# A change to a kernel

A Trainium2 kernel in Tile. Each change is traced through the code before it is run; then its result is given, and at the end why.

## The inputs

From the reference program:

~~~python
D_MODEL = 1024
BATCH = 1
SEQ = 1024
DEPTH = 1
DEC_BATCH = 1
DEC_SEQ = 64
PAST_LEN = 512
CHUNK = 64
D_MIX = D_MODEL
D_A = 3 * D_MIX // 8
D_B = D_MIX // 4
D_C = D_MIX - D_A - D_B
HGRN_HEAD = 64
HGRN_HEADS = D_A // HGRN_HEAD
HGRN_BLOCK = 16
S5_GROUP = 16
S5_GROUPS = D_B // S5_GROUP
S5_STATE = 64
LRU_BLOCK = 64
LRU_HEADS = D_C // LRU_BLOCK
CONV_W = 4
LRU_C = 8.0
D_FF = -(-8 * D_MODEL // (3 * 256)) * 256
D_IN = 4 * D_A + D_B + 2 * D_C
EPS = 1e-6
kernel_name = "hymba_hgrn2_s5_rglru_stream_step"
F32 = jnp.float32
_first_inputs = setup_inputs
_narrow_inputs = setup_inputs
~~~

The reference program's inputs, by name, type and shape:

~~~text
x_prompt: float32 [1, 1024, 1024]
x_sample: float32 [1, 64, 1024]
state_hgrn: float32 [1, 1, 6, 64, 64]
state_s5_re: float32 [1, 1, 16, 64]
state_s5_im: float32 [1, 1, 16, 64]
state_rglru: float32 [1, 1, 384]
cache_conv: float32 [1, 1, 3, 384]
norm_mix: float32 [1, 1024]
w_in: float32 [1, 1024, 2560]
hgrn_lb: float32 [1, 384]
hgrn_norm: float32 [1, 384]
s5_lam_re: float32 [1, 16, 64]
s5_lam_im: float32 [1, 16, 64]
s5_log_dt: float32 [1, 16]
s5_b_re: float32 [1, 16, 64, 16]
s5_b_im: float32 [1, 16, 64, 16]
s5_c_re: float32 [1, 16, 16, 64]
s5_c_im: float32 [1, 16, 16, 64]
s5_d: float32 [1, 256]
s5_w_glu: float32 [1, 256, 256]
s5_b_glu: float32 [1, 256]
s5_norm: float32 [1, 256]
lru_conv_w: float32 [1, 4, 384]
lru_conv_b: float32 [1, 384]
lru_wa: float32 [1, 6, 64, 64]
lru_ba: float32 [1, 384]
lru_wx: float32 [1, 6, 64, 64]
lru_bx: float32 [1, 384]
lru_lam: float32 [1, 384]
lru_norm: float32 [1, 384]
w_out: float32 [1, 1024, 1024]
norm_ffn: float32 [1, 1024]
w_ffn_gate: float32 [1, 1024, 2816]
w_ffn_up: float32 [1, 1024, 2816]
w_ffn_down: float32 [1, 2816, 1024]
norm_final: float32 [1024]
~~~

## The kernel

This version passes the check below. Parts that the changes do not touch are left out, as marked.

~~~python
import math
from contextlib import ExitStack
import concourse.bass as bass
import concourse.tile as tile
from concourse import mybir
from concourse._compat import with_exitstack
from concourse.masks import make_identity
F32 = mybir.dt.float32
F32R = mybir.dt.float32r
BF16 = mybir.dt.bfloat16
I32 = mybir.dt.int32
AF = mybir.ActivationFunctionType
OP = mybir.AluOpType
PSUM = bass.MemoryType.PSUM
D = 1024
NK = 8
SEQ = 1024
DEC = 64
DA, DB, DC = 384, 256, 384
DIN = 2560
DFF = 2816
EPS = 1e-6
TMAX = 384
NCOL = 137
NSLOT = 138
SAMP = 129
GELU_S = math.sqrt(2.0 / math.pi)
RSQRT_SEED = float(0x5F3759DF)
TINY = 1e-30
WPRIO = 400
E_MAX = 1e19
GELU_C = 0.044715
GROUPS = [
# ... lines 34 to 38 left out
def trunk(ctx: ExitStack, tc: tile.TileContext, I: dict, O: list):
    nc = tc.nc
    V, A, G, PE = nc.vector, nc.scalar, nc.gpsimd, nc.tensor
    tt = V.tensor_tensor
    ts = V.tensor_scalar
    stt = V.scalar_tensor_tensor
    (y_p, y_s, hg_p, sr_p, si_p, lru_p, cv_p, hg_s, sr_s, si_s, lru_s, cv_s) = O
    def mm(out, lhsT, rhs, start=True, stop=True, **kw):
        PE.matmul(out, lhsT, rhs, start=start, stop=stop, **kw)
    const = ctx.enter_context(tc.tile_pool(name="const", bufs=1))
    wp = ctx.enter_context(tc.tile_pool(name="wp", bufs=3))
    xin = ctx.enter_context(tc.tile_pool(name="xin", bufs=3))
    dram = ctx.enter_context(tc.tile_pool(name="dram", bufs=2, space=bass.MemoryType.DRAM))
    big = ctx.enter_context(tc.tile_pool(name="big", bufs=6))
    ident = const.tile([128, 128], F32, name="ident")
    make_identity(nc, ident)
    eps = const.tile([128, 1], F32, name="eps")
    V.memset(eps, EPS)
    ones_d = const.tile([128, 128], F32, name="ones_d")
    V.memset(ones_d, 1.0 / D)
    tiny = const.tile([128, 1], F32, name="tiny")
    V.memset(tiny, TINY)
    cols = const.tile([128, 128], F32, name="cols")
    COL = {}
    small = const.tile([128, 16], F32, name="small")
    def col(name, i, n=1):
        c = COL[name] + i
        return cols[:, c:c + n]
    def x_src(grp):
        for s0, n, kind in grp["segs"]:
            for o in range(0, n, 128):
                w = min(128, n - o)
                src = I["x_prompt"][0] if kind == "p" else I["x_sample"][0]
                r0 = grp["tok"] + s0 + o if kind == "p" else o
                yield s0 + o, w, src[r0:r0 + w, :]
    def y_dst(grp):
        for s0, n, kind in grp["segs"]:
            for o in range(0, n, 128):
                w = min(128, n - o)
                dst = y_p[0] if kind == "p" else y_s[0]
                r0 = grp["tok"] + s0 + o if kind == "p" else o
                yield s0 + o, w, dst[r0:r0 + w, :]
    def weights(src, r0, nk, c0):
        with tc.high_priority(offset=WPRIO):
            return weights_(src, r0, nk, c0)
    def weights_(src, r0, nk, c0):
        parts = []
        for h0 in range(0, nk, 4):
            n = min(4, nk - h0)
            raw = wp.tile([128, 4, 128], F32, tag="raw", name="raw", bufs=4)
            hi = wp.tile([128, 4, 128], F32R, tag="whi", name="whi", bufs=4)
            lo = wp.tile([128, 4, 128], F32R, tag="wlo", name="wlo", bufs=4)
# ... lines 91 to 98 left out
    def dense(out, parts, acts):
        n = len(parts)
        for k in range(n):
            wh, wl = parts[k]
            ah, al = acts(k)
            mm(out, wh, ah, start=(k == 0), stop=False)
            mm(out, wh, al, start=False, stop=False)
            mm(out, wl, ah, start=False, stop=(k == n - 1))
    chain = [None]
    NOSYNC = mybir.DependencyInfo(mybir.DependencyClass.NoSync, mybir.DependencyReason.DATA)
    def act(out, in_, func, **kw):
        ins = A.activation(out, in_, func, **kw).ins
        if chain[0] is not None:
            tc.add_manual_dep(ins, chain[0].name, NOSYNC, reason="table order")
        chain[0] = ins
    def newton_rsqrt(y, x, t):
        ts(y.bitcast(I32), x.bitcast(I32), -0.5, RSQRT_SEED, op0=OP.mult, op1=OP.add)
        for _ in range(3):
            tt(t, y, y, op=OP.mult)
            stt(t, t, -0.5, x, op0=OP.mult, op1=OP.mult)
            stt(y, t, 1.5, y, op0=OP.add, op1=OP.mult)
    x1, x2, mhl, sums = {}, {}, {}, {}
    def bigtile(name, dt=F32R):
        return big.tile([128, NK, TMAX], dt, tag="big", name=name)
    def mixsplit(gi, tiles):
        T = GROUPS[gi]["T"]
        mh, ml = mhl[gi] = tiles
        for k in range(NK):
            A.copy(mh[:, k, :T], mix[gi][:, k, :T])
            tt(ml[:, k, :T], mix[gi][:, k, :T], mh[:, k, :T].bitcast(F32), op=OP.subtract)
    def outproj(gi, pool, xpool, xtag, pst, psd):
        grp = GROUPS[gi]
        T = grp["T"]
        mh, ml = mhl[gi]
        xs = []
        for off, n, src in x_src(grp):
            x = xin.tile([128, D], F32, tag="x", name="x")
            nc.sync.dma_start(x[:n], src)
            xs.append((off, n, x))
        sacc = pool.tile([128, TMAX], F32, tag="sacc", name="sacc")
        sums[gi] = (sacc, pst, xpool, xtag)
        for dm in range(NK):
            parts = weights(I["w_out"][0], 0, NK, 128 * dm)
            pt = pst()
            for off, n, x in xs:
                PE.transpose(pt[:, off:off + n], x[:n, dm * 128:(dm + 1) * 128], ident[:n, :n])
            xT = xpool.tile([128, TMAX], F32, tag=xtag, name="xT", bufs=2)
            A.copy(xT[:, :T], pt[:, :T])
            o = psd()
            dense(o[:, :T], parts, lambda k: (mh[:, k, :T], ml[:, k, :T]))
            xo = x1[gi][:, dm, :T]
            tt(xo, o[:, :T], xT[:, :T], op=OP.add)
            if dm == 0:
                A.activation(sacc[:, :T], xo, AF.Square)
            else:
                A.activation(xT[:, :T], xo, AF.Square)
                tt(sacc[:, :T], sacc[:, :T], xT[:, :T], op=OP.add)
            yield
    def norm2(gi):
        T = GROUPS[gi]["T"]
        sacc, pst, pool, tag = sums[gi]
        pn = pst()
        mm(pn[:, :T], ones_d, sacc[:, :T])
        ms = pool.tile([128, TMAX], F32, tag=tag, name="ms", bufs=2)
        ts(ms[:, :T], pn[:, :T], EPS, None, op0=OP.add)
        nt = pool.tile([128, TMAX], F32, tag=tag, name="nt", bufs=2)
        newton_rsqrt(sacc[:, :T], ms[:, :T], nt[:, :T])
    def x2prep(gi, pool, tiles):
        T = GROUPS[gi]["T"]
        sacc = sums[gi][0]
        xh, xl = x2[gi] = tiles
        for k in range(NK):
            t_ = pool.tile([128, TMAX], F32, tag="xT", name="xT", bufs=2)
            stt(t_[:, :T], x1[gi][:, k, :T], col("nf", k), sacc[:, :T], op0=OP.mult, op1=OP.mult)
            A.copy(xh[:, k, :T], t_[:, :T])
            tt(xl[:, k, :T], t_[:, :T], xh[:, k, :T].bitcast(F32), op=OP.subtract)
    with ExitStack() as ph1:
        p1 = ph1.enter_context(tc.tile_pool(name="p1", bufs=1))
        ps = ph1.enter_context(tc.tile_pool(name="ps", bufs=1, space=PSUM))
        def ps_mm():
            return ps.tile([128, 512], F32, tag="mm", name="mm", bufs=3)
        def ps_mx():
            return ps.tile([128, 512], F32, tag="mx", name="mx", bufs=2)
        def ps_A():
            return ps.tile([128, 2, 512], F32, tag="pA", name="pA", bufs=1)
        rows = p1.tile([128, 128], F32, tag="rows", name="rows")
        nrow = 8
        ldt = p1.tile([8, 2], F32, tag="ldt", name="ldt")
        nc.scalar.dma_start(ldt, I["s5_log_dt"].rearrange("a (j q) -> (a j) q", q=2))
        V.tensor_copy(rows[0:8, :].rearrange("r (q p) -> r q p", q=2),
                      ldt[:, :, None].to_broadcast([8, 2, 64]))
        COL["dt"] = 0
        flat = [
            ("nm", I["norm_mix"].rearrange("a (r c) -> (a r) c", c=128), 8),
            ("lb", I["hgrn_lb"].rearrange("a (r c) -> (a r) c", c=128), 3),
            ("hn", I["hgrn_norm"].rearrange("a (r c) -> (a r) c", c=128), 3),
            ("s5d", I["s5_d"].rearrange("a (r c) -> (a r) c", c=128), 2),
            ("s5b", I["s5_b_glu"].rearrange("a (r c) -> (a r) c", c=128), 2),
            ("s5n", I["s5_norm"].rearrange("a (r c) -> (a r) c", c=128), 2),
            ("cw", I["lru_conv_w"].rearrange("a j (r c) -> (a j r) c", c=128), 12),
            ("cb", I["lru_conv_b"].rearrange("a (r c) -> (a r) c", c=128), 3),
            ("ba", I["lru_ba"].rearrange("a (r c) -> (a r) c", c=128), 3),
            ("bx", I["lru_bx"].rearrange("a (r c) -> (a r) c", c=128), 3),
# ... lines 202 to 204 left out
            ("h0", I["state_rglru"].rearrange("a b (r c) -> (a b r) c", c=128), 3),
            ("cc", I["cache_conv"].rearrange("a b j (r c) -> (a b j r) c", c=128), 9),
            ("lre", I["s5_lam_re"].rearrange("a (j q) p -> (a j) (q p)", q=2), 8),
            ("lim", I["s5_lam_im"].rearrange("a (j q) p -> (a j) (q p)", q=2), 8),
            ("sr", I["state_s5_re"].rearrange("a b (j q) p -> (a b j) (q p)", q=2), 8),
            ("si", I["state_s5_im"].rearrange("a b (j q) p -> (a b j) (q p)", q=2), 8),
        ]
        for i, (name, ap, n) in enumerate(flat):
            COL[name] = nrow
            nc.scalar.dma_start(rows[nrow:nrow + n, :], ap)
            nrow += n
        pr = ps_mm()
        PE.transpose(pr[:, :nrow], rows[:nrow, :], ident[:nrow, :nrow])
        V.tensor_copy(cols[:, :nrow], pr[:, :nrow])
        us = big.tile([128, 2, 8, NCOL], F32, tag="big", name="us")
        G.memset(us[:, :, :, 128:129], 0.0)
        mix = {}
        xn = {}
        def phase0(gi):
            grp = GROUPS[gi]
            T = grp["T"]
            hi = big.tile([128, NK, TMAX], F32R, tag="big", name=f"xh{gi}")
            lo = big.tile([128, NK, TMAX], F32R, tag="big", name=f"xl{gi}")
            xn[gi] = (hi, lo)
            xs = []
            sq = xin.tile([128, 12], F32, tag="ss", name="ss", bufs=2)
            V.memset(sq, 1.0)
            for i, (off, n, src) in enumerate(x_src(grp)):
                x = xin.tile([128, D], F32, tag="x", name="x")
                nc.sync.dma_start(x[:n], src)
                A.activation(hi[:n].rearrange("p k t -> p (k t)")[:, :D], x[:n], AF.Square,
                             accum_out=sq[:n, i:i + 1])
                xs.append((off, n, x))
                yield
            ts(sq[:, 0:3], sq[:, 0:3], 1.0 / D, EPS, op0=OP.mult, op1=OP.add)
            newton_rsqrt(sq[:, 3:6], sq[:, 0:3], sq[:, 6:9])
            for i, (off, n, x) in enumerate(xs):
                ts(x[:n], x[:n], sq[:n, 3 + i:4 + i], None, op0=OP.mult)
            for k in range(NK):
                pt = ps_mm()
                for off, n, x in xs:
                    PE.transpose(pt[:, off:off + n], x[:n, k * 128:(k + 1) * 128], ident[:n, :n])
                A.activation(hi[:, k, :T], pt[:, :T], AF.Copy, scale=col("nm", k))
                stt(lo[:, k, :T], pt[:, :T], col("nm", k), hi[:, k, :T].bitcast(F32),
                    op0=OP.mult, op1=OP.subtract)
                yield
        def proj(gi, c0):
            T = GROUPS[gi]["T"]
            hi, lo = xn[gi]
            parts = weights(I["w_in"][0], 0, NK, c0)
            o = ps_mm()
            dense(o[:, :T], parts, lambda k: (hi[:, k, :T], lo[:, k, :T]))
            return o[:, :T]
        def uproj(gi):
            grp = GROUPS[gi]
            for m in range(2):
                o = proj(gi, 1536 + 128 * m)
                for s0, n, kind in grp["segs"]:
                    c0 = grp["cb"] if kind == "p" else SAMP
                    V.tensor_copy(us[:, m, :, c0:c0 + n // 8],
                                  o[:, s0:s0 + n].rearrange("p (c t) -> p t c", t=8))
                yield
        def inproj(gi, push):
            grp = GROUPS[gi]
            T = grp["T"]
            def tile_(name, w=TMAX):
                return p1.tile([128, w], F32, tag=name, name=name, bufs=2)
            for p in range(3):
                o = proj(gi, 1792 + 128 * p)
                xr = tile_("xr", TMAX + 6)
                off = 0
                for s0, n, kind in grp["segs"]:
                    if kind == "p":
                        V.tensor_copy(xr[:, off:off + 3], tail[:, p, :])
                    else:
                        c = COL["cc"]
                        V.tensor_copy(xr[:, off:off + 3], cols[:, c + p:c + p + 7:3])
                    A.copy(xr[:, off + 3:off + 3 + n], o[:, s0:s0 + n])
                    if kind == "p":
                        V.tensor_copy(tail[:, p, :], xr[:, off + n:off + n + 3])
                        if gi == 2:
                            V.tensor_copy(fin[:, 19 + p:19 + p + 7:3], xr[:, off + n:off + n + 3])
                    else:
                        V.tensor_copy(fin[:, 47 + p:47 + p + 7:3], xr[:, off + n:off + n + 3])
                    off += n + 3
                yield
                o = proj(gi, 2176 + 128 * p)
                gr, t1 = tile_("gr"), p1.tile([128, 3 * NCOL], F32, tag="sgt", name="gt")
                A.activation(t1[:, :T], o, AF.Square)
                ts(t1[:, :T], t1[:, :T], GELU_C, 1.0, op0=OP.mult, op1=OP.add)
                tt(t1[:, :T], o, t1[:, :T], op=OP.mult)
                act(t1[:, :T], t1[:, :T], AF.Tanh, scale=GELU_S)
                stt(gr[:, :T], t1[:, :T], 1.0, o, op0=OP.add, op1=OP.mult)
                yield
                o = proj(gi, 384 + 128 * p)
                e = tile_("f")
                act(e[:, :T], o, AF.Exp, scale=-1.0)
                yield
                o = proj(gi, 128 * p)
                q = tile_("q")
                A.copy(q[:, :T], o)
                yield
                o = proj(gi, 768 + 128 * p)
                v = tile_("v")
                A.copy(v[:, :T], o)
                yield
                o = proj(gi, 1152 + 128 * p)
                g = tile_("g")
                act(g[:, :T], o, AF.Tanh, scale=0.5)
                stt(g[:, :T], g[:, :T], 1.0, o, op0=OP.add, op1=OP.mult)
                push(unit(gi, p, e, q, v, g, xr, gr))
                yield
        pending = []
        def flush_ln():
            todo = pending[:]
            pending.clear()
            for ap, _ in todo:
                act(ap, ap, AF.Ln, bias=eps, scale=1.0)
            return todo
        def flush_exp(todo):
            for ap, done in todo:
                act(ap, ap, AF.Exp, scale=-0.5)
                done()
        def unit(gi, p, f, q, v, g, xr, gr):
            grp = GROUPS[gi]
            T = grp["T"]
            nch = T // 64
            def tmp(name):
                return p1.tile([128, TMAX], F32, tag=name, name=name, bufs=1)
            def v3(t_, n):
                return t_[:, :T].rearrange("p (b i) -> p b i", i=n)
            xc, la, r, t1 = tmp("xc"), tmp("la"), tmp("lr"), xr
            off = 0
            for s0, n, kind in grp["segs"]:
                o = xc[:, s0:s0 + n]
                ts(o, xr[:, off:off + n], col("cw", p), col("cb", p), op0=OP.mult, op1=OP.add)
                for j in range(1, 4):
                    stt(o, xr[:, off + j:off + j + n], col("cw", 3 * j + p), o,
# ... lines 343 to 396 left out
                def lru_done():
                    for j in range(3):
                        o = mix[gi][:, 5 + j, :T]
                        stt(o, o, hc[:, 9 + j:10 + j], lsq[:, :T], op0=OP.mult, op1=OP.mult)
# ... lines 401 to 412 left out
            yield
            def odd(t_):
                return t_[:, :T].rearrange("p (b z i) -> p b z i", z=2, i=16)[:, :, 1, :]
            def even(t_):
                return t_[:, :T].rearrange("p (b z i) -> p b z i", z=2, i=16)[:, :, 0, :]
            def half(t_, n=TMAX // 2):
                return t_[:, :T // 2].rearrange("p (b i) -> p b i", i=16)
            def second(t_):
                return t_[:, :T].rearrange("p (c z i) -> p c z i", z=2, i=32)[:, :, 1, :]
            def first(t_):
                return t_[:, :T].rearrange("p (c z i) -> p c z i", z=2, i=32)[:, :, 0, :]
            def half32(t_):
                return t_[:, :T // 2].rearrange("p (c i) -> p c i", i=32)
            q32, q64, k64 = (p1.tile([128, TMAX // 2], F32, tag=n, name=n) for n in ("q32", "q64", "k64"))
            eh = p1.tile([128, TMAX // 2], F32, tag="eh", name="eh", bufs=2)
            act(half(eh), odd(G16), AF.Exp)
            tt(half(q32), odd(q), half(eh), op=OP.mult)
            eh = p1.tile([128, TMAX // 2], F32, tag="eh", name="eh", bufs=2)
# ... lines 431 to 435 left out
            eh = p1.tile([128, TMAX // 2], F32, tag="eh", name="eh", bufs=2)
            act(half32(eh), second(G32), AF.Exp)
            tt(half32(q64), second(q), half32(eh), op=OP.mult)
            eh = p1.tile([128, TMAX // 2], F32, tag="eh", name="eh", bufs=2)
# ... lines 440 to 455 left out
            vt = p1.tile([128, 3, 128], F32, tag="vt", name="vt")
            kt = p1.tile([128, 3, 128], F32, tag="kt", name="kt")
# ... lines 458 to 498 left out
            po = ps.tile([128, 512], F32, tag="po", name="po", bufs=1)
# ... lines 500 to 505 left out
            S = St[p]
            for c in range(nch):
# ... lines 508 to 520 left out
                if not seg_s:
                    S["cur"] = 1 - S["cur"]
                if gi == 2 and c >= nch - 2:
                    dst = hg_s if seg_s else hg_p
                    for h in range(2):
                        hs = slice(64 * h, 64 * h + 64)
                        nc.gpsimd.dma_start(dst[0, 0, 2 * p + h], nxt[hs, hs])
                yield
            sq = p1.tile([128, TMAX], F32, tag="sqn", name="sqn", bufs=2)
            A.activation(sq[:, :T], po[:, :T], AF.Square)
            om = mix[gi][:, p, :T]
            stt(om, po[:, :T], hc[:, p:p + 1], g[:, :T], op0=OP.mult, op1=OP.mult)
            pn = ps_mx()
            mm(pn[:, :T], ones_h, sq[:, :T])
            A.copy(sq[:, :T], pn[:, :T])
            pending.append((sq[:, :T], lambda: tt(om, om, sq[:, :T], op=OP.mult)))
            yield
        ck = p1.tile([128, 30, 8], F32, tag="ck", name="ck")
        PW = p1.tile([128, 2, 9, 8], F32, tag="PW", name="PW")
        def cmul(o_r, o_i, a_r, a_i, b_r, b_i, t1, t2, eng=None):
            f = (eng or V).tensor_tensor
            f(t1, a_r, b_r, op=OP.mult)
            f(t2, a_i, b_i, op=OP.mult)
            f(o_r, t1, t2, op=OP.subtract)
            f(t1, a_r, b_i, op=OP.mult)
            f(t2, a_i, b_r, op=OP.mult)
            f(o_i, t1, t2, op=OP.add)
        S5 = {}
        def s5_params():
# ... lines 550 to 569 left out
            t3 = p1.tile([128, 3, 8], F32, tag="ct3", name="ct3")
            ti = p1.tile([128, 8], I32, tag="cti", name="cti")
# ... lines 572 to 629 left out
            ta, tb = ck[:, 26:30, :], p1.tile([128, 4, 8], F32, tag="ctb", name="ctb")
# ... lines 631 to 637 left out
        def t2k(name, shape, **kw):
            return p1.tile(shape, F32, tag=name, name=name, **kw)
        def s5_setup(qd):
            js = slice(2 * qd, 2 * qd + 2)
            gs = slice(4 * qd, 4 * qd + 4)
            def gsl(ap):
                return ap[0].rearrange("(j q) p n -> q p j n", q=2)
            br, bi = t2k("sbr", [128, 2, 16]), t2k("sbi", [128, 2, 16])
# ... lines 646 to 664 left out
            t2 = t2k("st2", [128, 2, 9, 16])
            def bc(ap):
                return ap[:, js, None].to_broadcast([128, 2, 16])
            cmul(bbr, bbi, bc(S5["gr"]), bc(S5["gi"]), br, bi, t1[:, :, 0, :], t2[:, :, 0, :])
            yield
            car, cai = t2k("scar", [128, 2, 9, 16]), t2k("scai", [128, 2, 9, 16])
            def pw(i):
                return PW[:, i, :, js].rearrange("p k j -> p j k")[:, :, :, None].to_broadcast([128, 2, 9, 16])
            def cb(ap):
                return ap[:, :, None, :].to_broadcast([128, 2, 9, 16])
            for j in range(2):
# ... lines 676 to 684 left out
            MV = t2k("sMV", [128, 2, 2, 128])
# ... lines 686 to 715 left out
            MT = t2k("sMT", [128, 4, 128])
# ... lines 717 to 752 left out
        def s5_run(qd):
# ... lines 754 to 757 left out
            ud = dram.tile([4, 8, 16, NCOL], F32, tag="ud", name="ud")
# ... lines 759 to 762 left out
            X = [t2k(f"sX{i}", [128, 2, NSLOT]) for i in range(2)]
# ... lines 764 to 780 left out
            H = []
# ... lines 782 to 814 left out
            yd = dram.tile([4, 8, 16, NCOL], F32, tag="yd", name="yd")
# ... lines 816 to 819 left out
        def s5_post():
            for ci, (a, b) in enumerate(((0, 3), (3, 6), (6, 8))):
# ... lines 822 to 844 left out
                sq = p1.tile([128, 4 * NCOL], F32, tag=("sU2", "sysb", "sMV")[ci], name="sq")
# ... lines 846 to 850 left out
                mm(pn[:, :w], ones_b, sq[:, :w])
                A.copy(sq[:, :w], pn[:, :w])
                def done(a=a, b=b, w=w, z=z, sq=sq):
                    sv = sq[:, :w].rearrange("p (t c) -> p t c", c=NCOL)
                    for gi in range(3):
                        grp = GROUPS[gi]
                        for m in range(2):
                            for s0, n, kind in grp["segs"]:
                                c0 = grp["cb"] if kind == "p" else SAMP
                                cs = slice(c0, c0 + n // 8)
                                stt(mix[gi][:, 3 + m, s0:s0 + n].rearrange("p (c t) -> p t c", t=8)[:, a:b, :],
                                    z[m][:, :, cs], hc[:, 14 + m:15 + m], sv[:, :, cs],
                                    op0=OP.mult, op1=OP.mult)
                pending.append((sq[:, :w], done))
                yield
        def run(g):
            for _ in g:
                pass
        class Side:
            def __init__(self, rate):
                self.q, self.rate, self.acc = [], rate, 0.0
            def push(self, g):
                self.q.append(g)
            def advance(self):
                while self.q:
                    try:
                        next(self.q[0])
                        return True
                    except StopIteration:
                        self.q.pop(0)
                return False
            def step(self):
                self.acc += self.rate
                while self.acc >= 1.0:
                    self.acc -= 1.0
                    if not self.advance():
                        self.acc = 0.0
                        return
        mixers, s5s = Side(3.5), Side(2.3)
        def drive(main):
            for _ in main:
                mixers.step()
                s5s.step()
        run(phase0(2))
        run(uproj(2))
        lbv, oml, spn = small[:, 0:3], small[:, 3:6], small[:, 6:9]
        e0, e1, e2 = small[:, 9:12], small[:, 12:15], p1.tile([128, 3], F32, tag="e2", name="e2")
        tt(e0, col("lb", 0, 3), col("lb", 0, 3), op=OP.subtract)
        act(e0, e0, AF.Exp)
        V.reciprocal(e1, e0)
        tt(e0, e0, e1, op=OP.mult)
        tt(lbv, e0, e0, op=OP.subtract)
        ts(oml, lbv, -1.0, 1.0, op0=OP.mult, op1=OP.add)
        ts(e0, col("lam", 0, 3), -1.0, None, op0=OP.mult)
        tt(e1, col("lam", 0, 3), e0, op=OP.min)
        act(e1, e1, AF.Exp)
        ts(e2, e1, 2.0, None, op0=OP.add)
        V.reciprocal(e2, e2)
        tt(e1, e1, e2, op=OP.mult)
        tt(e2, e1, e1, op=OP.mult)
        acc = p1.tile([128, 3], F32, tag="e3", name="e3")
# ... lines 912 to 915 left out
        tt(acc, acc, e1, op=OP.mult)
        ts(e0, e0, 0.0, None, op0=OP.max)
        stt(spn, acc, 2.0, e0, op0=OP.mult, op1=OP.add)
        sp4 = p1.tile([128, 6], F32, tag="sp8", name="sp4")
        ts(sp4[:, 0:3], spn, 4.0, None, op0=OP.mult)
        ts(sp4[:, 3:6], spn, -4.0, None, op0=OP.mult)
        hc = p1.tile([128, 16], F32, tag="hc", name="hc")
# ... lines 923 to 928 left out
        ones_h = p1.tile([128, 128], F32, tag="ones_h", name="ones_h")
# ... lines 930 to 932 left out
        ones_b = p1.tile([128, 128], F32, tag="ones_b", name="ones_b")
        V.memset(ones_b, 1.0 / (16 * DB))
        ones_c = p1.tile([128, 128], F32, tag="ones_c", name="ones_c")
        V.memset(ones_c, 1.0 / (4 * DC))
        smask = {}
        for n in (16, 32, 64):
            smask[n] = p1.tile([128, TMAX], BF16, tag=f"sm{n}", name=f"sm{n}")
            G.memset(smask[n], 1.0)
            G.memset(smask[n].rearrange("p (b i) -> p b i", i=n)[:, :, 0:1], 0.0)
        cidx = p1.tile([128, 64], I32, tag="qm", name="cidx")
        ridx = p1.tile([128, 64], I32, tag="km", name="ridx")
        m16 = p1.tile([128, 64], I32, tag="m16", name="m16")
        m32 = p1.tile([128, 32], I32, tag="m32", name="m32")
        mt = p1.tile([128, 64], I32, tag="qs", name="mt")
        mf = p1.tile([128, 64], F32, tag="ks", name="mf")
        mg = p1.tile([128, 64], F32, tag="vt", name="mg")
# ... lines 949 to 951 left out
        tt(mf, cidx, ridx, op=OP.is_ge)
        ts(cidx, cidx, 4, None, op0=OP.arith_shift_right)
        ts(ridx, ridx, 4, None, op0=OP.arith_shift_right)
        tt(mg, cidx, ridx, op=OP.is_equal)
        tt(m16, mf, mg, op=OP.mult)
        ts(mt, ridx, 1, None, op0=OP.bitwise_or)
        tt(mf, cidx, mt, op=OP.is_equal)
        tt(mg, mt, ridx, op=OP.is_gt)
        tt(mt, mf, mg, op=OP.mult)
        V.tensor_copy(m32.rearrange("p (a b) -> p a b", a=2),
                      mt.rearrange("p (a z b) -> p a z b", a=2, z=2)[:, :, 1, :])
        am = p1.tile([128, 2, 3, 128], F32, tag="am", name="am")
        G.memset(am, 0.0)
        k32 = p1.tile([128, TMAX], F32, tag="k32", name="k32")
        G.memset(k32, 0.0)
        St = []
        for p in range(3):
            l = []
            for i in range(3):
                t_ = p1.tile([128, 128], F32, tag=f"S{p}{i}", name=f"S{p}{i}")
# ... lines 972 to 977 left out
        wab = p1.tile([128, 3, 128], F32, tag="wab", name="wab")
        wxb = p1.tile([128, 3, 128], F32, tag="wxb", name="wxb")
# ... lines 980 to 986 left out
        wglu = p1.tile([128, 2, 256], F32, tag="wglu", name="wglu")
        nc.scalar.dma_start(wglu, I["s5_w_glu"][0].rearrange("(k p) c -> p k c", p=128))
        tail = p1.tile([128, 3, 3], F32, tag="tail", name="tail")
        G.memset(tail, 0.0)
        hlast = p1.tile([128, 3], F32, tag="hlast", name="hlast")
        G.memset(hlast, 0.0)
        fin = p1.tile([128, 56], F32, tag="fin", name="fin")
        lsq = p1.tile([128, TMAX], F32, tag="lsq", name="lsq")
        dsrc = t2k("dsrc", [16, 16])
        nc.scalar.dma_start(dsrc, I["s5_d"][0].rearrange("(g n) -> g n", n=16))
        drep = t2k("rows", [16, 8, 16])
        V.tensor_copy(drep, dsrc[:, None, :].to_broadcast([16, 8, 16]))
        pd_ = ps_mm()
        PE.transpose(pd_[:, :16], drep.rearrange("g t n -> g (t n)"), ident[:16, :16])
        dcol = t2k("dcol", [128, 16])
        V.tensor_copy(dcol, pd_[:, :16])
        s5s.push(s5_params())
        s5s.push(s5_setup(0))
        for gi in (1, 0):
            run(phase0(gi))
            drive(uproj(gi))
        for gi in range(3):
            mix[gi] = big.tile([128, NK, TMAX], F32, tag="big", name=f"mix{gi}")
        s5s.push(s5_run(0))
        for qd in range(1, 4):
            s5s.push(s5_setup(qd))
            s5s.push(s5_run(qd))
        s5s.push(s5_post())
        for gi in range(3):
            if gi:
                run(phase0(gi))
            drive(inproj(gi, mixers.push))
        while s5s.advance():
            pass
        mixers.rate = 6.0
        mixsplit(0, (bigtile("mh0"), bigtile("ml0")))
        x1[0] = bigtile("x1_0", F32)
        drive(outproj(0, const, p1, "xr", ps_mm, ps_mm))
        while mixers.advance():
            pass
        flush_exp(flush_ln())
        norm2(0)
        pf = ps_mm()
        PE.transpose(pf[:56, :128], fin, ident)
        frow = p1.tile([128, 128], F32, tag="rows", name="frow")
        V.tensor_copy(frow[:56, :], pf[:56, :128])
        for b, (a_, b_, c_, d_) in ((0, (sr_p, si_p, lru_p, cv_p)), (28, (sr_s, si_s, lru_s, cv_s))):
            nc.gpsimd.dma_start(a_.rearrange("a b (j q) p -> (a b j) (q p)", q=2), frow[b:b + 8, :])
            nc.gpsimd.dma_start(b_.rearrange("a b (j q) p -> (a b j) (q p)", q=2), frow[b + 8:b + 16, :])
            nc.gpsimd.dma_start(c_.rearrange("a b (r c) -> (a b r) c", c=128), frow[b + 16:b + 19, :])
            nc.gpsimd.dma_start(d_.rearrange("a b j (r c) -> (a b j r) c", c=128), frow[b + 19:b + 28, :])
    p2 = ctx.enter_context(tc.tile_pool(name="p2", bufs=1))
    ps2 = ctx.enter_context(tc.tile_pool(name="ps2", bufs=1, space=PSUM))
    def ps_t():
        return ps2.tile([128, 512], F32, tag="pt", name="pt", bufs=2)
    def ps_d():
        return ps2.tile([128, 512], F32, tag="pd", name="pd", bufs=2)
    def extile(name, dt=F32R):
        return p2.tile([128, NK, GROUPS[2]["T"]], dt, tag="ex", name=name, bufs=2)
    x1[1] = p2.tile([128, NK, TMAX], F32, name="x1_1")
    x1[2] = p2.tile([128, NK, GROUPS[2]["T"]], F32, name="x1_2")
    mixsplit(1, (bigtile("mh1"), bigtile("ml1")))
    x2prep(0, p2, (bigtile("x2h0"), bigtile("x2l0")))
    for _ in outproj(1, p2, p2, "xT", ps_t, ps_d):
        pass
    mixsplit(2, (extile("mh2"), extile("ml2")))
    norm2(1)
    x2prep(1, p2, (bigtile("x2h1"), bigtile("x2l1")))
    for _ in outproj(2, p2, p2, "xT", ps_t, ps_d):
        pass
    norm2(2)
    x2prep(2, p2, (bigtile("x2h2"), extile("x2l2")))
    nfb = xin.tile([128, D], F32, tag="x", name="nfb")
    nc.sync.dma_start(nfb, bass.AP(tensor=I["norm_final"].tensor, offset=I["norm_final"].offset,
                                     ap=[[0, 128], [1, D]]))
    ffg = [5, 5, 4, 4, 4]
    f0 = 0
    for fi, nf in enumerate(ffg):
        hid = []
        for m in range(f0, f0 + nf):
            wg = weights(I["w_ffn_gate"][0], 0, NK, 128 * m)
            wu = weights(I["w_ffn_up"][0], 0, NK, 128 * m)
            hh = p2.tile([128, SEQ + DEC], F32R, tag="hh", name="hh", bufs=5)
            hl = p2.tile([128, SEQ + DEC], F32R, tag="hl", name="hl", bufs=5)
            hid.append((hh, hl))
            for gi, grp in enumerate(GROUPS):
                T, t0 = grp["T"], grp["tok"]
                xh, xl = x2[gi]
                pg = ps2.tile([128, 512], F32, tag="pg", name="pg", bufs=2)
                dense(pg[:, :T], wg, lambda k: (xh[:, k, :T], xl[:, k, :T]))
                pu = ps2.tile([128, 512], F32, tag="pu", name="pu", bufs=2)
                dense(pu[:, :T], wu, lambda k: (xh[:, k, :T], xl[:, k, :T]))
                s_ = p2.tile([128, TMAX], F32, tag="xT", name="sil", bufs=2)
                A.activation(s_[:, :T], pg[:, :T], AF.Silu)
                tt(s_[:, :T], pu[:, :T], s_[:, :T], op=OP.mult)
                A.copy(hh[:, t0:t0 + T], s_[:, :T])
                tt(hl[:, t0:t0 + T], s_[:, :T], hh[:, t0:t0 + T].bitcast(F32), op=OP.subtract)
        last = fi == len(ffg) - 1
        def down(parts, gi, dm):
            T, t0 = GROUPS[gi]["T"], GROUPS[gi]["tok"]
            o = ps_d()
            dense(o[:, :T], parts, lambda k: (hid[k][0][:, t0:t0 + T], hid[k][1][:, t0:t0 + T]))
            tt(x1[gi][:, dm, :T], o[:, :T], x1[gi][:, dm, :T], op=OP.add)
        if not last:
            for dm in range(NK):
                parts = weights(I["w_ffn_down"][0], 128 * f0, nf, 128 * dm)
                for gi in range(3):
                    down(parts, gi, dm)
        else:
            for gi, grp in enumerate(GROUPS):
# ... lines 1097 to 1099 left out
                for off, n, dst in y_dst(grp):
                    hv = []
                    sc = xin.tile([128, 4], F32, tag="fs", name="fs", bufs=2)
                    yt = xin.tile([128, D], F32, tag="x", name="yt")
# ... lines 1104 to 1118 left out
_INS = ['x_prompt', 'x_sample', 'state_hgrn', 'state_s5_re', 'state_s5_im', 'state_rglru', 'cache_conv',
# ... lines 1120 to 1123 left out
_OUTS = [(1, 1024, 1024), (1, 64, 1024),
         (1, 1, 6, 64, 64), (1, 1, 16, 64), (1, 1, 16, 64), (1, 1, 384), (1, 1, 3, 384),
         (1, 1, 6, 64, 64), (1, 1, 16, 64), (1, 1, 16, 64), (1, 1, 384), (1, 1, 3, 384)]
def kernel(**inputs):
# ... lines 1128 to 1133 left out
    for name in _INS:
        a = _np.ascontiguousarray(inputs[name])
        arrays[f"in_{name}_dram"] = a
        args[name] = nc.dram_tensor(f"in_{name}_dram", a.shape, mybir.dt.from_np(a.dtype),
                                    kind="ExternalInput").ap()
    outs = [nc.dram_tensor(f"out_{i}_dram", s, F32, kind="ExternalOutput").ap()
# ... lines 1140 to 1145 left out
~~~

## The check

Each version is built for the chip and then run in the instruction-level simulator with its race detector on. The run must end, and the outputs must be finite and agree with the reference within bounds. A version can fail by a data race, a semaphore race, a deadlock, NaN or inf, wrong values, a read of memory that it has not written, or a refusal by the build. The simulator fills memory that was never written with NaN and refuses most reads of bytes that still belong to an earlier tile. Tile gives a tile its slot at its first write; tiles of one tag take their slots in the order in which the code first writes them, while other ready work may be reordered; a deadlock over slots is found when the kernel is built.

## Change 1, to the kernel above

~~~diff
--- before.py
+++ after.py
@@ -135,14 +135,14 @@
             x = xin.tile([128, D], F32, tag="x", name="x")
             nc.sync.dma_start(x[:n], src)
             xs.append((off, n, x))
-        sacc = pool.tile([128, TMAX], F32, tag="sacc", name="sacc")
+        sacc = pool.tile([128, TMAX], F32, tag="sacc", name="sacc", bufs=1 if gi == 0 else 2)
         sums[gi] = (sacc, pst, xpool, xtag)
         for dm in range(NK):
             parts = weights(I["w_out"][0], 0, NK, 128 * dm)
             pt = pst()
             for off, n, x in xs:
                 PE.transpose(pt[:, off:off + n], x[:n, dm * 128:(dm + 1) * 128], ident[:n, :n])
-            xT = xpool.tile([128, TMAX], F32, tag=xtag, name="xT", bufs=2)
+            xT = xpool.tile([128, TMAX], F32, tag=xtag, name="xT", bufs=2 if xpool is not pool else 4)
             A.copy(xT[:, :T], pt[:, :T])
             o = psd()
             dense(o[:, :T], parts, lambda k: (mh[:, k, :T], ml[:, k, :T]))
@@ -159,19 +159,28 @@
         sacc, pst, pool, tag = sums[gi]
         pn = pst()
         mm(pn[:, :T], ones_d, sacc[:, :T])
-        ms = pool.tile([128, TMAX], F32, tag=tag, name="ms", bufs=2)
+        ms = pool.tile([128, TMAX], F32, tag=tag, name="ms", bufs=2 if gi == 0 else 4)
         ts(ms[:, :T], pn[:, :T], EPS, None, op0=OP.add)
-        nt = pool.tile([128, TMAX], F32, tag=tag, name="nt", bufs=2)
+        nt = pool.tile([128, TMAX], F32, tag=tag, name="nt", bufs=2 if gi == 0 else 4)
         newton_rsqrt(sacc[:, :T], ms[:, :T], nt[:, :T])
     def x2prep(gi, pool, tiles):
         T = GROUPS[gi]["T"]
         sacc = sums[gi][0]
         xh, xl = x2[gi] = tiles
         for k in range(NK):
-            t_ = pool.tile([128, TMAX], F32, tag="xT", name="xT", bufs=2)
+            t_ = pool.tile([128, TMAX], F32, tag="xT", name="xT", bufs=4)
             stt(t_[:, :T], x1[gi][:, k, :T], col("nf", k), sacc[:, :T], op0=OP.mult, op1=OP.mult)
             A.copy(xh[:, k, :T], t_[:, :T])
             tt(xl[:, k, :T], t_[:, :T], xh[:, k, :T].bitcast(F32), op=OP.subtract)
+            yield
+    def weave(*gens):
+        gens = list(gens)
+        while gens:
+            for g in gens[:]:
+                try:
+                    next(g)
+                except StopIteration:
+                    gens.remove(g)
     with ExitStack() as ph1:
         p1 = ph1.enter_context(tc.tile_pool(name="p1", bufs=1))
         ps = ph1.enter_context(tc.tile_pool(name="ps", bufs=1, space=PSUM))
@@ -182,14 +191,7 @@
         def ps_A():
             return ps.tile([128, 2, 512], F32, tag="pA", name="pA", bufs=1)
         rows = p1.tile([128, 128], F32, tag="rows", name="rows")
-        nrow = 8
-        ldt = p1.tile([8, 2], F32, tag="ldt", name="ldt")
-        nc.scalar.dma_start(ldt, I["s5_log_dt"].rearrange("a (j q) -> (a j) q", q=2))
-        V.tensor_copy(rows[0:8, :].rearrange("r (q p) -> r q p", q=2),
-                      ldt[:, :, None].to_broadcast([8, 2, 64]))
-        COL["dt"] = 0
         flat = [
-            ("nm", I["norm_mix"].rearrange("a (r c) -> (a r) c", c=128), 8),
             ("lb", I["hgrn_lb"].rearrange("a (r c) -> (a r) c", c=128), 3),
             ("hn", I["hgrn_norm"].rearrange("a (r c) -> (a r) c", c=128), 3),
             ("s5d", I["s5_d"].rearrange("a (r c) -> (a r) c", c=128), 2),
@@ -209,13 +211,16 @@
             ("sr", I["state_s5_re"].rearrange("a b (j q) p -> (a b j) (q p)", q=2), 8),
             ("si", I["state_s5_im"].rearrange("a b (j q) p -> (a b j) (q p)", q=2), 8),
         ]
-        for i, (name, ap, n) in enumerate(flat):
+        nrow = 8
+        for name, ap, n in flat:
             COL[name] = nrow
-            nc.scalar.dma_start(rows[nrow:nrow + n, :], ap)
             nrow += n
+        nmr = p1.tile([8, 128], F32, tag="scl", name="nmr")
+        nc.scalar.dma_start(nmr, I["norm_mix"].rearrange("a (r c) -> (a r) c", c=128))
         pr = ps_mm()
-        PE.transpose(pr[:, :nrow], rows[:nrow, :], ident[:nrow, :nrow])
-        V.tensor_copy(cols[:, :nrow], pr[:, :nrow])
+        PE.transpose(pr[:, :8], nmr, ident[:8, :8])
+        nmc = p1.tile([128, 8], F32, tag="nmc", name="nmc")
+        V.tensor_copy(nmc, pr[:, :8])
         us = big.tile([128, 2, 8, NCOL], F32, tag="big", name="us")
         G.memset(us[:, :, :, 128:129], 0.0)
         mix = {}
@@ -244,8 +249,8 @@
                 pt = ps_mm()
                 for off, n, x in xs:
                     PE.transpose(pt[:, off:off + n], x[:n, k * 128:(k + 1) * 128], ident[:n, :n])
-                A.activation(hi[:, k, :T], pt[:, :T], AF.Copy, scale=col("nm", k))
-                stt(lo[:, k, :T], pt[:, :T], col("nm", k), hi[:, k, :T].bitcast(F32),
+                A.activation(hi[:, k, :T], pt[:, :T], AF.Copy, scale=nmc[:, k:k + 1])
+                stt(lo[:, k, :T], pt[:, :T], nmc[:, k:k + 1], hi[:, k, :T].bitcast(F32),
                     op0=OP.mult, op1=OP.subtract)
                 yield
         def proj(gi, c0):
@@ -259,10 +264,11 @@
             grp = GROUPS[gi]
             for m in range(2):
                 o = proj(gi, 1536 + 128 * m)
-                for s0, n, kind in grp["segs"]:
-                    c0 = grp["cb"] if kind == "p" else SAMP
-                    V.tensor_copy(us[:, m, :, c0:c0 + n // 8],
-                                  o[:, s0:s0 + n].rearrange("p (c t) -> p t c", t=8))
+                with tc.high_priority(offset=WPRIO):
+                    for s0, n, kind in grp["segs"]:
+                        c0 = grp["cb"] if kind == "p" else SAMP
+                        V.tensor_copy(us[:, m, :, c0:c0 + n // 8],
+                                      o[:, s0:s0 + n].rearrange("p (c t) -> p t c", t=8))
                 yield
         def inproj(gi, push):
             grp = GROUPS[gi]
@@ -271,47 +277,53 @@
                 return p1.tile([128, w], F32, tag=name, name=name, bufs=2)
             for p in range(3):
                 o = proj(gi, 1792 + 128 * p)
-                xr = tile_("xr", TMAX + 6)
-                off = 0
-                for s0, n, kind in grp["segs"]:
-                    if kind == "p":
-                        V.tensor_copy(xr[:, off:off + 3], tail[:, p, :])
-                    else:
-                        c = COL["cc"]
-                        V.tensor_copy(xr[:, off:off + 3], cols[:, c + p:c + p + 7:3])
-                    A.copy(xr[:, off + 3:off + 3 + n], o[:, s0:s0 + n])
-                    if kind == "p":
-                        V.tensor_copy(tail[:, p, :], xr[:, off + n:off + n + 3])
-                        if gi == 2:
-                            V.tensor_copy(fin[:, 19 + p:19 + p + 7:3], xr[:, off + n:off + n + 3])
-                    else:
-                        V.tensor_copy(fin[:, 47 + p:47 + p + 7:3], xr[:, off + n:off + n + 3])
-                    off += n + 3
+                with tc.high_priority(offset=WPRIO):
+                    xr = tile_("xr", TMAX + 6)
+                    off = 0
+                    for s0, n, kind in grp["segs"]:
+                        if kind == "p":
+                            V.tensor_copy(xr[:, off:off + 3], tail[:, p, :])
+                        else:
+                            c = COL["cc"]
+                            V.tensor_copy(xr[:, off:off + 3], cols[:, c + p:c + p + 7:3])
+                        A.copy(xr[:, off + 3:off + 3 + n], o[:, s0:s0 + n])
+                        if kind == "p":
+                            V.tensor_copy(tail[:, p, :], xr[:, off + n:off + n + 3])
+                            if gi == 2:
+                                V.tensor_copy(fin[:, 19 + p:19 + p + 7:3], xr[:, off + n:off + n + 3])
+                        else:
+                            V.tensor_copy(fin[:, 47 + p:47 + p + 7:3], xr[:, off + n:off + n + 3])
+                        off += n + 3
                 yield
                 o = proj(gi, 2176 + 128 * p)
-                gr, t1 = tile_("gr"), p1.tile([128, 3 * NCOL], F32, tag="sgt", name="gt")
-                A.activation(t1[:, :T], o, AF.Square)
-                ts(t1[:, :T], t1[:, :T], GELU_C, 1.0, op0=OP.mult, op1=OP.add)
-                tt(t1[:, :T], o, t1[:, :T], op=OP.mult)
-                act(t1[:, :T], t1[:, :T], AF.Tanh, scale=GELU_S)
-                stt(gr[:, :T], t1[:, :T], 1.0, o, op0=OP.add, op1=OP.mult)
+                with tc.high_priority(offset=WPRIO):
+                    gr, t1 = tile_("gr"), p1.tile([128, 3 * NCOL], F32, tag="sgt", name="gt")
+                    A.activation(t1[:, :T], o, AF.Square)
+                    ts(t1[:, :T], t1[:, :T], GELU_C, 1.0, op0=OP.mult, op1=OP.add)
+                    tt(t1[:, :T], o, t1[:, :T], op=OP.mult)
+                    act(t1[:, :T], t1[:, :T], AF.Tanh, scale=GELU_S)
+                    stt(gr[:, :T], t1[:, :T], 1.0, o, op0=OP.add, op1=OP.mult)
                 yield
                 o = proj(gi, 384 + 128 * p)
-                e = tile_("f")
-                act(e[:, :T], o, AF.Exp, scale=-1.0)
+                with tc.high_priority(offset=WPRIO):
+                    e = tile_("f")
+                    act(e[:, :T], o, AF.Exp, scale=-1.0)
                 yield
                 o = proj(gi, 128 * p)
-                q = tile_("q")
-                A.copy(q[:, :T], o)
+                with tc.high_priority(offset=WPRIO):
+                    q = tile_("q")
+                    A.copy(q[:, :T], o)
                 yield
                 o = proj(gi, 768 + 128 * p)
-                v = tile_("v")
-                A.copy(v[:, :T], o)
+                with tc.high_priority(offset=WPRIO):
+                    v = tile_("v")
+                    A.copy(v[:, :T], o)
                 yield
                 o = proj(gi, 1152 + 128 * p)
-                g = tile_("g")
-                act(g[:, :T], o, AF.Tanh, scale=0.5)
-                stt(g[:, :T], g[:, :T], 1.0, o, op0=OP.add, op1=OP.mult)
+                with tc.high_priority(offset=WPRIO):
+                    g = tile_("g")
+                    act(g[:, :T], o, AF.Tanh, scale=0.5)
+                    stt(g[:, :T], g[:, :T], 1.0, o, op0=OP.add, op1=OP.mult)
                 push(unit(gi, p, e, q, v, g, xr, gr))
                 yield
         pending = []
@@ -324,7 +336,9 @@
         def flush_exp(todo):
             for ap, done in todo:
                 act(ap, ap, AF.Exp, scale=-0.5)
-                done()
+                g = done()
+                if g is not None:
+                    s5s.push(g)
         def unit(gi, p, f, q, v, g, xr, gr):
             grp = GROUPS[gi]
             T = grp["T"]
@@ -533,7 +547,7 @@
             pn = ps_mx()
             mm(pn[:, :T], ones_h, sq[:, :T])
             A.copy(sq[:, :T], pn[:, :T])
-            pending.append((sq[:, :T], lambda: tt(om, om, sq[:, :T], op=OP.mult)))
+            pending.append((sq[:, :T], lambda: tt(om, om, sq[:, :T], op=OP.mult) and None))
             yield
         ck = p1.tile([128, 30, 8], F32, tag="ck", name="ck")
         PW = p1.tile([128, 2, 9, 8], F32, tag="PW", name="PW")
@@ -861,6 +875,7 @@
                                 stt(mix[gi][:, 3 + m, s0:s0 + n].rearrange("p (c t) -> p t c", t=8)[:, a:b, :],
                                     z[m][:, :, cs], hc[:, 14 + m:15 + m], sv[:, :, cs],
                                     op0=OP.mult, op1=OP.mult)
+                            yield
                 pending.append((sq[:, :w], done))
                 yield
         def run(g):
@@ -893,8 +908,18 @@
                 s5s.step()
         run(phase0(2))
         run(uproj(2))
+        ldt = p1.tile([8, 2], F32, tag="ldt", name="ldt")
+        nc.sync.dma_start(ldt, I["s5_log_dt"].rearrange("a (j q) -> (a j) q", q=2))
+        V.tensor_copy(rows[0:8, :].rearrange("r (q p) -> r q p", q=2),
+                      ldt[:, :, None].to_broadcast([8, 2, 64]))
+        COL["dt"] = 0
+        for i, (name, ap, n) in enumerate(flat):
+            (nc.gpsimd if i % 2 else nc.sync).dma_start(rows[COL[name]:COL[name] + n, :], ap)
+        pr = ps_mm()
+        PE.transpose(pr[:, :nrow], rows[:nrow, :], ident[:nrow, :nrow])
+        V.tensor_copy(cols[:, :nrow], pr[:, :nrow])
         lbv, oml, spn = small[:, 0:3], small[:, 3:6], small[:, 6:9]
-        e0, e1, e2 = small[:, 9:12], small[:, 12:15], p1.tile([128, 3], F32, tag="e2", name="e2")
+        e0, e1, e2 = small[:, 9:12], small[:, 12:15], p1.tile([128, 3], F32, tag="e2b", name="e2")
         tt(e0, col("lb", 0, 3), col("lb", 0, 3), op=OP.subtract)
         act(e0, e0, AF.Exp)
         V.reciprocal(e1, e0)
@@ -1005,8 +1030,6 @@
         for gi in (1, 0):
             run(phase0(gi))
             drive(uproj(gi))
-        for gi in range(3):
-            mix[gi] = big.tile([128, NK, TMAX], F32, tag="big", name=f"mix{gi}")
         s5s.push(s5_run(0))
         for qd in range(1, 4):
             s5s.push(s5_setup(qd))
@@ -1015,6 +1038,11 @@
         for gi in range(3):
             if gi:
                 run(phase0(gi))
+            if gi == 0:
+                mix[0] = bigtile("mix0", F32)
+            if gi == 1:
+                mix[1] = bigtile("mix1", F32)
+                mix[2] = bigtile("mix2", F32)
             drive(inproj(gi, mixers.push))
         while s5s.advance():
             pass
@@ -1046,16 +1074,12 @@
     x1[1] = p2.tile([128, NK, TMAX], F32, name="x1_1")
     x1[2] = p2.tile([128, NK, GROUPS[2]["T"]], F32, name="x1_2")
     mixsplit(1, (bigtile("mh1"), bigtile("ml1")))
-    x2prep(0, p2, (bigtile("x2h0"), bigtile("x2l0")))
-    for _ in outproj(1, p2, p2, "xT", ps_t, ps_d):
-        pass
+    weave(outproj(1, p2, p2, "xT", ps_t, ps_d), x2prep(0, p2, (bigtile("x2h0"), bigtile("x2l0"))))
     mixsplit(2, (extile("mh2"), extile("ml2")))
     norm2(1)
-    x2prep(1, p2, (bigtile("x2h1"), bigtile("x2l1")))
-    for _ in outproj(2, p2, p2, "xT", ps_t, ps_d):
-        pass
+    weave(outproj(2, p2, p2, "xT", ps_t, ps_d), x2prep(1, p2, (bigtile("x2h1"), bigtile("x2l1"))))
     norm2(2)
-    x2prep(2, p2, (bigtile("x2h2"), extile("x2l2")))
+    weave(x2prep(2, p2, (bigtile("x2h2"), extile("x2l2"))))
     nfb = xin.tile([128, D], F32, tag="x", name="nfb")
     nc.sync.dma_start(nfb, bass.AP(tensor=I["norm_final"].tensor, offset=I["norm_final"].offset,
                                      ap=[[0, 128], [1, D]]))
@@ -1076,7 +1100,7 @@
                 dense(pg[:, :T], wg, lambda k: (xh[:, k, :T], xl[:, k, :T]))
                 pu = ps2.tile([128, 512], F32, tag="pu", name="pu", bufs=2)
                 dense(pu[:, :T], wu, lambda k: (xh[:, k, :T], xl[:, k, :T]))
-                s_ = p2.tile([128, TMAX], F32, tag="xT", name="sil", bufs=2)
+                s_ = p2.tile([128, TMAX], F32, tag="xT", name="sil", bufs=4)
                 A.activation(s_[:, :T], pg[:, :T], AF.Silu)
                 tt(s_[:, :T], pu[:, :T], s_[:, :T], op=OP.mult)
                 A.copy(hh[:, t0:t0 + T], s_[:, :T])
~~~

### Trace

1. The hunks, in order.
 - outproj: `sacc` takes `bufs=1` for gi 0 and 2 otherwise; `xT` takes 4 in p2.
 - norm2/x2prep: tag `xT` takes 4 in p2; x2prep becomes a generator; `weave` is new.
 - Column load: `nm` leaves `flat`. `nmr` (p1 tag `scl`, [8,128]) is transposed into `nmc` [128,8]. The `rows` loads are split off.
 - phase0: the scale operand is `nmc[:, k:k + 1]`.
 - uproj/inproj: evacuations run under `tc.high_priority(offset=WPRIO)`.
 - flush_exp: a generator returned by `done()` is pushed to `s5s`. The HGRN lambda ends in `and None`; the s5 `done` gains a `yield`.
 - After `run(uproj(2))`: `ldt`, row DMAs on sync/gpsimd, transpose into `cols`; `e2` gets tag `e2b`.
 - `mix` tiles (tag `big`, 6 slots) are created at gi 0 and gi 1.
 - Phase 2: outproj and x2prep are woven; `sil` takes 4.

2. Does anything read `cols` before its new write? Between the old and new places run phase0(2) and uproj(2). phase0 reads `nmc`, written by `V.tensor_copy(nmc, pr[:, :8])` beforehand; uproj reads no column. The first reader is `tt(e0, col("lb", 0, 3), ...)`, after `V.tensor_copy(cols[:, :nrow], ...)`. `COL` is filled from `nrow = 8` upward, and `COL["dt"] = 0` owns rows 0..7. Each `flat` entry fills its own n rows, so `rows[:nrow]` is fully written. No printed use of `col("nm")` remains.

3. Are the new operands legal? The transpose of `nmr` has 8 input partitions, identity [8,8] and output [128,8] in one PSUM bank. `nmc[:, k:k+1]` is a [128,1] fp32 SBUF pointer operand on ScalarE and VectorE, as the column was before. The row DMAs go DRAM to SBUF with no cast. Tag `rows` is first written by `rows`, then `drep`, then `frow`, in code order. Other uses of `scl`, if any, are in omitted lines.

4. Can the `big` ring deadlock? Code order is us, xh2, xl2, xh1, xl1, xh0, xl0. The seventh tile, xl0, takes xh2's or xl2's slot, free after uproj(2). During inproj(0) the live tiles are us, xh0, xl0, mix0: four. phase0(1) then adds xh1', xl1': six even if xh0 and xl0 are still draining. mix1 then needs xh0's or xl0's slot, whose last readers are inproj(0)'s matmuls, earlier in code. At gi 2, us + three mix + one pair is six. xl2' waits for inproj(1)'s matmuls, also earlier. If mix2 is first written after phase0(2), the count still does not exceed six.

5. The end of phase 1: `while s5s.advance()` ends every reader of us. Then mh0, ml0, x1_0 join mix0..2: six. In phase 2, mh1, ml1, mix1, mix2, x1_0 are live; mix0, mh0, ml0 are finished. mix1 ends with mixsplit(1), so x2h0, x2l0 with x1_0, mix2, mh1, ml1 make six at the first trip of the weave. After mixsplit(2), mix2 is done; outproj(1) is done too. x1_0, x2h0, x2l0, x2h1, x2l1 are five; x2h2 makes six. x2l2 takes an `ex` slot after outproj(2) has finished with mh2/ml2.

6. The weave with `sacc`: x2prep(1) reads gi 1's `sacc` on every trip k = 0..7, while outproj(2) writes its own on trip dm = 0. With one slot, gi 2's first write would wait for a read placed later. `bufs=1 if gi == 0 else 2` gives p2 two slots, so it closes. gi 0's `sacc` is in const and is finished by norm2(0) before the weave. Each `xT` tile is finished within its own trip, so four slots rotate. norm2(1) precedes the second weave.

7. Is p2 over space? In bytes per partition: const 512+32+512+32+512+64+1536 = 3200. wp 3×4×2048 = 24576. xin 12288+128+64 = 12480. big 6×12288 = 73728. p2, with T = 320 for group 2 (1088−768): x1_1 12288, x1_2 10240, ex 20480, hh+hl 10×4352 = 43520, xT 6144, sacc 3072, together 95744. The total is 209728 against about 208 KiB, as the Trainium skill's SBUF page counts usable space. About 3,100 bytes remain; the omitted tail lines may allocate, and that cannot be formed. In p1, `nmc` adds 32 bytes, and `scl` at most 512 if new.

8. The delayed `done`: could mixsplit(0) read channels 3..4 before they are written? A flush pushes the generators; `while s5s.advance(): pass` drains them before `mixsplit(0, ...)`. A generator pushed by the last `flush_exp(flush_ln())` would never run. But the version before passes, and its mixsplit(0) reads channels 3..4 of mix0. The s5 entries' Exp and stt must therefore be issued before that line, so their flush happens earlier. The new yields are queued behind s5_post and do not delay it. What remains at the end is HGRN or LRU entries. The lambda's `and None` returns None; the printed body of `lru_done` shows no return value.

9. Could `done` look up `mix[1]` before it exists? Through inproj(0) s5s gets about (4+18)×2.3, or 50, advances, while s5_post sits behind nine generators. Their yield counts are in omitted lines. Generators also look up `mix[gi]` only when advanced. Nothing printed shows an early access. The sq tiles on `sU2`, `sysb`, `sMV` are held longer, but no s5 setup or run follows.

10. High priority: do first writes or the act chain turn around? `act` adds only edges to an earlier activation, so no cycle forms. Each evacuation depends on its own proj and on slots whose last users come earlier in code. The `tail` copies keep their tracked read/write order. The PSUM `mm` tag has 3 slots and an evacuation releases one. Only ready order changes.

11. Weighing: no printed fault is certain. The riskiest new access is the delayed s5 write into `mix`, closed by `while s5s.advance(): pass` before mixsplit(0). The residue is space in phase 2 and hidden yield counts. The forecast is a pass.

Verdict before the run: it passes the check (chance of passing: 80 in 100).

### Result

The version passed the check.

## Why change 1 passed

A near version deadlocked:

~~~text
DeadlockException: Deadlock detected!
Tile nfb_7327 (needed by I-7328, InstDMACopy from kernel.py::1084) is waiting for a slot of tag 'x' of pool 'xin' (bufs=3); all of that tag's slots are held by x_6872, x_6874, x_6876.
Tile sacc_6878 (needed by I-6923, InstActivation from kernel.py::152) is waiting for a slot of tag 'sacc' (without tag= or offset=, a tile's tag is its name) of pool 'p2' (bufs=1); all of that tag's slots are held by sacc_6437.
[cut]
~~~

From that version to this one:

~~~diff
--- before.py
+++ after.py
@@ -136,5 +136,5 @@
             nc.sync.dma_start(x[:n], src)
             xs.append((off, n, x))
-        sacc = pool.tile([128, TMAX], F32, tag="sacc", name="sacc")
+        sacc = pool.tile([128, TMAX], F32, tag="sacc", name="sacc", bufs=1 if gi == 0 else 2)
         sums[gi] = (sacc, pst, xpool, xtag)
         for dm in range(NK):
~~~

The place that could most easily have broken is the second weave: `weave(outproj(2, p2, p2, "xT", ps_t, ps_d), x2prep(1, p2, ...))`. Each trip of `x2prep(1)` reads group 1's `sacc` in `stt(t_[:, :T], x1[gi][:, k, :T], col("nf", k), sacc[:, :T], ...)`. `outproj(2)` writes its own `sacc` on its first trip, at `A.activation(sacc[:, :T], xo, AF.Square)`, while x2prep's reads for k = 0 to 7 still lie ahead in the code.

The line that keeps this right is `bufs=1 if gi == 0 else 2`: in p2, groups 1 and 2 get a slot each.

The near version differs only there. Its message shows `sacc_6878` waiting for tag `sacc` of pool `p2` (bufs=1), held by `sacc_6437`. In the printed code only `outproj(1)` and `outproj(2)` make `sacc` tiles in p2, so these are group 2's and group 1's tiles. The `nfb` wait on tag `x` follows: the x tiles are held by transposes of later outproj trips, which likely stall behind the blocked one.

Before the change one slot sufficed, because `x2prep(1)` ran to its end before `outproj(2)` began. The deciding rule, slot given at first write in code order, is stated under the check; the message shows the wait that follows from it.

On a chip. No chip run of this version is shown, and a pass in the simulator leaves that open.

The trace in hindsight. Step 6 decided it: eight reads of group 1's `sacc` against a write at dm = 0, closed by two slots. The near version's message confirms exactly that pairing. The sum in step 7 recounts to 209728 with about 3,100 bytes left, and the pass settles the doubt about the omitted tail lines. Step 9's count of advances recounts as (4+18)×2.3 = 50.6, and its worry about early `mix[1]` access is settled too. Step 8 rested partly on the earlier version passing and on omitted flush lines; steps 3, 7 and 9 also leaned on left-out lines. One clause of step 6 is loose: group 0's `sacc` has its last write in `norm2(0)`, but `x2prep(0)` still reads it through the first weave; it is the only `sacc` in const, so nothing waits for its slot.

To carry over. When two loops that ran one after the other are interleaved, check every tag that both use: if one loop still reads its tile after the other's first write under that tag, and those reads cannot be reordered ahead of the work that waits, one slot can deadlock, and a slot for each avoids it.
